# A change to a kernel

A Trainium2 kernel in Tile. Each change is traced through the code before it is run; then its result is given, and at the end why.

## The inputs

From the reference program:

~~~python
D_MODEL = 1024
BATCH = 1
SEQ = 1024
DEPTH = 1
ATT_HEADS = 8
ATT_HEAD_DIM = 64
ATT_WIDTH = ATT_HEADS * ATT_HEAD_DIM
ATT_PATTERNS = ((128, 1), (512, 4), (2048, 16))
ATT_BLOCK = 128
SSD_HEADS = 8
SSD_HEAD_DIM = 64
SSD_WIDTH = SSD_HEADS * SSD_HEAD_DIM
SSD_GROUPS = 2
SSD_STATE = 128
SSD_CHUNK = 128
SSD_CONV_CH = SSD_WIDTH + 2 * SSD_GROUPS * SSD_STATE
DT_MIN = 0.001
DT_MAX = 0.1
LRU_WIDTH = 512
LRU_BLOCKS = 8
LRU_BLOCK_W = LRU_WIDTH // LRU_BLOCKS
LRU_C = 8.0
CONV_WIDTH = 4
D_MIX = ATT_WIDTH + SSD_WIDTH + LRU_WIDTH
IN_COLS = 3 * ATT_WIDTH + SSD_WIDTH + SSD_CONV_CH + SSD_HEADS + 2 * LRU_WIDTH
D_FF = ((8 * D_MODEL + 3 * 256 - 1) // (3 * 256)) * 256
NORM_EPS = 1e-6
SSD_NORM_EPS = 1e-5
kernel_name = 'hybrid_dilated_attn_ssd_rglru_block'
~~~

The reference program's inputs, by name, type and shape:

~~~text
x: float32 [1, 1024, 1024]
norm_mix: float32 [1, 1024]
w_in: float32 [1, 1024, 4104]
ssd_conv_w: float32 [1, 4, 1024]
ssd_conv_b: float32 [1, 1024]
ssd_dt_bias: float32 [1, 8]
ssd_a_log: float32 [1, 8]
ssd_d: float32 [1, 8]
ssd_norm: float32 [1, 512]
lru_conv_w: float32 [1, 4, 512]
lru_conv_b: float32 [1, 512]
lru_wa: float32 [1, 8, 64, 64]
lru_ba: float32 [1, 512]
lru_wx: float32 [1, 8, 64, 64]
lru_bx: float32 [1, 512]
lru_lambda: float32 [1, 512]
w_out: float32 [1, 1536, 1024]
norm_ffn: float32 [1, 1024]
w_gate: float32 [1, 1024, 2816]
w_up: float32 [1, 1024, 2816]
w_down: float32 [1, 2816, 1024]
norm_final: float32 [1024]
~~~

## The kernel

This version passes the check below. Parts that the changes do not touch are left out, as marked.

~~~python
from contextlib import ExitStack
import concourse.bass as bass
import concourse.tile as tile
from concourse import mybir
from concourse._compat import with_exitstack
F32 = mybir.dt.float32
F32R = mybir.dt.float32r
AF = mybir.ActivationFunctionType
ALU = mybir.AluOpType
AX = mybir.AxisListType
PSUM = bass.MemoryType.PSUM
DRAM = bass.MemoryType.DRAM
P = 128
S = 1024
H2 = 512
KD = 8
NH = 8
NFF = 22
DEPTH = 2
NPOST = 7
NXB = 2
NATT = 1
GLAG = 2
PC = {}
# ... lines 25 to 29 left out
NPC = _o
@with_exitstack
def tile_hybrid_block(ctx: ExitStack, tc: tile.TileContext, xT, w_in, w_dt, w_out, w_gu, w_dn, lru_g, prm,
                      c_ident, c_tri, c_last, c_alibi, outT, probe=None, stop=None):
    nc = tc.nc
    V, A, G, T = nc.vector, nc.scalar, nc.gpsimd, nc.tensor
    dma = nc.sync.dma_start
    const = ctx.enter_context(tc.tile_pool(name="const", bufs=1))
    hp = ctx.enter_context(tc.tile_pool(name="hp", bufs=16))
    ep = ctx.enter_context(tc.tile_pool(name="ep", bufs=4))
    wp = ctx.enter_context(tc.tile_pool(name="wp", bufs=2))
    sm = ctx.enter_context(tc.tile_pool(name="sm", bufs=2))
    dr = ctx.enter_context(tc.tile_pool(name="dr", bufs=1, space=DRAM))
    pctx = ExitStack()
    psm = pctx.enter_context(tc.tile_pool(name="psl", bufs=3, space=PSUM))
    ps2 = pctx.enter_context(tc.tile_pool(name="ps2", bufs=2, space=PSUM))
    ps1 = pctx.enter_context(tc.tile_pool(name="ps1", bufs=1, space=PSUM))
    def slot(pool, tag, dt=F32, bufs=None):
        return pool.tile([P, S], dt, name=tag, tag=tag, bufs=bufs)
    def bank():
        return psm.tile([P, H2], F32, name="mm", tag="mm")
    def ev():
        return slot(ep, "e")
    def f(ap):
        return ap.bitcast(F32)
    def sub(eng, out, a, b):
        eng.tensor_tensor(out=out, in0=a, in1=b, op=ALU.subtract)
    def mul(eng, out, a, b):
        return eng.tensor_tensor(out=out, in0=a, in1=b, op=ALU.mult)
    def add(eng, out, a, b):
        return eng.tensor_tensor(out=out, in0=a, in1=b, op=ALU.add)
    def act(out, in_, func, **kw):
        return A.activation(out=out, in_=in_, func=func, **kw)
    def split(src, hi, lo, le=None):
        act(hi, src, AF.Copy)
        sub(le or V, lo, src, f(hi))
    def wload(src, pool=None, le=None):
        st = wp.tile([P, S], F32, name="wst", tag="wst", bufs=2)
        dma(out=st, in_=src)
        hi = (pool or wp).tile([P, S], F32R, name="whi", tag="whi", bufs=2)
        lo = (pool or wp).tile([P, S], F32R, name="wlo", tag="wlo", bufs=2)
        split(st, hi, lo, le or V)
        return hi, lo
    def proj_unit(ps, whi, wlo, ahi, alo, nk, half, ks=None):
        sl = slice(half * H2, half * H2 + H2)
        for k in ks or range(nk):
            ws = slice(k * P, k * P + P)
            for n, (w, a) in enumerate(((whi, ahi[k]), (whi, alo[k]), (wlo, ahi[k]))):
                T.matmul(ps, lhsT=w[:, ws], rhs=a[:, sl], start=(k == 0 and n == 0), stop=(k == nk - 1 and n == 2))
    pr = const.tile([P, NPC], F32, name="pr")
    def pc(name, i=0, n=1, rows=slice(0, P)):
        o, w = PC[name]
        return pr[rows, o + i:o + i + n]
    ident = const.tile([P, P], F32, name="ident")
    identr = const.tile([P, P], F32R, name="identr")
    tri = const.tile([P, P], F32, name="tri")
    elast = const.tile([P, P], F32, name="elast")
    ones = const.tile([P, P], F32, name="ones")
    rB = const.tile([P, S], F32, name="rB", tag="rB")
    rtok = const.tile([P, KD], F32, name="rtok")
    V.memset(ones, 1.0)
    eps = const.tile([P, 1], F32, name="eps")
    def rsqrt_small(out, sums, n, eps):
        w = out.shape[-1]
        v = sm.tile([P, 8], F32, name="rv", tag="rv")[:, :w]
        y = sm.tile([P, 8], F32, name="ry", tag="ry")[:, :w]
        V.tensor_scalar(out=v, in0=sums, scalar1=1.0 / n, scalar2=eps, op0=ALU.mult, op1=ALU.add)
        act(y, v, AF.Sqrt)
        V.reciprocal(out=out, in_=y)
        mul(V, y, out, out)
        mul(V, y, y, v)
        V.tensor_scalar(out=y, in0=y, scalar1=-0.5, scalar2=1.5, op0=ALU.mult, op1=ALU.add)
        return mul(V, out, out, y)
    pn_last, rn_last, sp_last = [None], [None], [None]
    def rnorm_small(sums, n, eps, pn_pool, tag="p1"):
        nb = sums[0].shape[-1] // P
        pn = pn_pool.tile([P, 8], F32, name=tag, tag=tag)[:, :nb]
        for tb in range(nb):
            for j, s in enumerate(sums):
                pn_last[0] = T.matmul(pn[:, tb:tb + 1], lhsT=s[:, tb * P:tb * P + P], rhs=ones[:, 0:1],
                                      start=(j == 0), stop=(j == len(sums) - 1))
        rn = sm.tile([P, 8], F32, name="rn", tag="rn")[:, :nb]
        rn_last[0] = rsqrt_small(rn, pn, n, eps)
        return rn
    def spread(pb, rn):
        w = rn.shape[-1]
        hi, lo = (sm.tile([P, 8], F32R, name=n, tag=n)[:, :w] for n in ("rnh", "rnl"))
        V.tensor_copy(hi, rn)
        sub(V, lo, rn, f(hi))
        for b in range(w):
            for r in (hi, lo):
                sp_last[0] = T.matmul(pb[:, b * P:b * P + P], lhsT=r[:, b:b + 1].broadcast_to([P, P]), rhs=identr,
                                      start=(r is hi), stop=(r is lo))
        return pb
    def rnorm(sums, n, eps, pool, pn_pool, tag="pb"):
        return spread(pool.tile([P, sums[0].shape[-1]], F32, name=tag, tag=tag), rnorm_small(sums, n, eps, pn_pool))
# ... lines 126 to 129 left out
    def in_proj_gen(chunk, dst, w=None):
        whi, wlo = w or wload(w_in[chunk])
        for hf in range(2):
            ps = bank()
            proj_unit(ps, whi, wlo, hhi, hlo, KD, hf)
            sl = slice(hf * H2, hf * H2 + H2)
            out_last[0] = mul(V, dst[:, sl], ps, rB[:, sl])
            yield
    def in_proj(chunk, dst):
        for _ in in_proj_gen(chunk, dst):
            pass
    with tc.tile_pool(name="np", bufs=2) as npool:
        sqs = []
        wdt = const.tile([P, KD, 40], F32R, name="wdt")
        V.memset(f(wdt), 0.0)
        wd = npool.tile([P, 64], F32, name="wd", tag="wd", bufs=1)
        p2t = [ps2.tile([P, S], F32, name="p2", tag="p2") for _ in range(2)]
# ... lines 147 to 149 left out
        def early(kk, which):
            ws = slice(kk * P, kk * P + P)
            for j in which:
                (whi, wlo), os = w01[j], outs[j]
                for n, (w, a) in enumerate(((whi, hhi[kk]), (whi, hlo[kk]), (wlo, hhi[kk]))):
                    for hf in range(2):
                        last_mm[0] = T.matmul(os[hf], lhsT=w[:, ws], rhs=a[:, hf * H2:hf * H2 + H2],
                                              start=(kk == 0 and n == 0), stop=(kk == KD - 1 and n == 2))
# ... lines 158 to 187 left out
        rn = rnorm_small(sqs[:1], 1024.0, 1e-6, ps1)
        V.tensor_copy(rtok, rn)
        early(KD - 1, (0, 1))
        for hf in range(2):
            pb = spread(ps1.tile([P, H2], F32, name="p1", tag="p1"), rn[:, 4 * hf:4 * hf + 4])
# ... lines 193 to 202 left out
    def softplus_small(dst, x, shape, neg=False):
        t = [sm.tile(shape, F32, name=f"sp{i}", tag=f"sp{i}", bufs=1) for i in range(5)]
# ... lines 205 to 207 left out
        V.tensor_scalar(out=d, in0=y, scalar1=2.0, scalar2=None, op0=ALU.add)
        V.reciprocal(out=d, in_=d)
        mul(V, w, y, d)
        mul(V, w2, w, w)
        V.tensor_scalar(out=q, in0=w2, scalar1=2.0 / 17.0, scalar2=2.0 / 15.0, op0=ALU.mult, op1=ALU.add)
# ... lines 213 to 216 left out
        V.tensor_scalar(out=d, in0=x, scalar1=(-1.0 if neg else 1.0), scalar2=0.0, op0=ALU.mult, op1=ALU.max)
        add(V, dst, d, q)
    def conv(y, x, wname, bname, c):
        act(y, x, AF.Identity, scale=pc(wname, 4 * c + 3), bias=pc(bname, c))
        for k in range(3):
            d = 3 - k
            V.scalar_tensor_tensor(out=y[:, d:], in0=x[:, :S - d], scalar=pc(wname, 4 * c + k), in1=y[:, d:],
                                   op0=ALU.mult, op1=ALU.add)
    yspill = dr.tile([8, P, S], F32, name="yspill")
    qkd = dr.tile([8, 2, P, S], F32R, name="qkd")
    vd = dr.tile([4, P, S], F32, name="vd")
    acd = dr.tile([NH, S], F32, name="acd")
    ssd_ctx = ExitStack()
    sp = ssd_ctx.enter_context(tc.tile_pool(name="sp", bufs=1))
    xs = sp.tile([P, 4, S], F32, name="xs")
    bct = sp.tile([P, 4, S], F32, name="bct")
    clam = const.tile([P, 4], F32, name="clam")
    with tc.issue_after(last_act.ins):
        softplus_small(clam, pc("lam", 0, 4), [P, 4], neg=True)
    V.tensor_scalar(out=clam, in0=clam, scalar1=-8.0, scalar2=None, op0=ALU.mult)
    with tc.tile_pool(name="lp", bufs=1) as lp:
# ... lines 238 to 245 left out
        def lru_front(c):
            xp, g = (xp0, g0) if c == 0 else (xp1 if c == 1 else ev(), slot(lp, "g", bufs=2))
            if c > 1:
                in_proj(28 + c, xp)
            if c > 0:
                in_proj(24 + c, g)
            xc = slot(lp, "xc", bufs=2)
            conv(xc, xp, "lcw", "lcb", c)
            return xc, g
        def xbc(c):
            xp = ev()
            in_proj(16 + c, xp)
            y = bct[:, c - 4, :] if c >= 4 else xs[:, c, :]
            conv(y, xp, "scw", "scb", c)
            act(y, y, AF.Silu)
        XB = [4, 5, 6, 7, 0, 1, 2, 3]
        fr = lru_front(0)
        for c in range(4):
# ... lines 264 to 272 left out
            for m, bname in ((0, "lba"), (1, "lbx")):
                t = slot(lp, "ri", bufs=2)
                pg = ps2.tile([P, S], F32, name="p2", tag="p2")
# ... lines 276 to 300 left out
    pd = ps2.tile([P, S], F32, name="p2", tag="p2")
    for hf in range(2):
        sl = slice(hf * H2, hf * H2 + H2)
# ... lines 304 to 312 left out
    pt = ps1.tile([P, 64], F32, name="p1", tag="p1")
    for c in range(8):
        T.transpose(pt[:, 8 * c:8 * c + 8], dtr[:, c * P:c * P + P], ident[0:8, 0:8])
    dt = const.tile([P, 8, NH], F32, name="dt")
# ... lines 317 to 319 left out
    ab = const.tile([P, 8], F32, name="ab")
    with tc.issue_after(last_act.ins):
        act(ab, pc("alog", 0, 8), AF.Exp)
    V.tensor_scalar(out=ab, in0=ab, scalar1=-1.0, scalar2=None, op0=ALU.mult)
    da = const.tile([P, 8, NH], F32, name="da")
    mul(V, da, dt, ab.unsqueeze(1).broadcast_to([P, 8, NH]))
    pa = ps1.tile([P, 64], F32, name="p1", tag="p1")
    T.matmul(pa, lhsT=tri, rhs=da.rearrange("p c h -> p (c h)"), start=True, stop=True)
    acs = const.tile([P, 8, NH], F32, name="acs")
    V.tensor_copy(acs.rearrange("p c h -> p (c h)"), pa)
    pl = ps1.tile([P, 64], F32, name="p1", tag="p1")
    T.matmul(pl, lhsT=elast, rhs=acs.rearrange("p c h -> p (c h)"), start=True, stop=True)
    dec = const.tile([P, 8, NH], F32, name="dec")
    cdec = const.tile([P, 8, NH], F32, name="cdec")
# ... lines 334 to 336 left out
    pat = ps2.tile([P, S], F32, name="p2", tag="p2")
    for c in range(8):
        T.transpose(pat[0:8, c * P:c * P + P], acs[:, c, :], ident)
    acT = sp.tile([NH, S], F32, name="acT")
# ... lines 341 to 349 left out
    def qkv_fill():
        for g in range(2):
# ... lines 352 to 368 left out
            for j in (2 * g, 2 * g + 4, 2 * g + 1, 2 * g + 5):
                t = ev()
                for hf, _ in enumerate(in_proj_gen(j, t)):
                    sl = slice(hf * H2, hf * H2 + H2)
                    hl = ep.tile([P, 2, H2], F32R, name="e", tag="e")
# ... lines 374 to 377 left out
    def paced(gen, after):
        with tc.issue_after(after.ins):
            next(gen, None)
    pctx = ExitStack()
    psm = pctx.enter_context(tc.tile_pool(name="psm", bufs=3, space=PSUM))
# ... lines 383 to 385 left out
    wk = wctx.enter_context(tc.tile_pool(name="wk", bufs=2))
    psw = wctx.enter_context(tc.tile_pool(name="psw", bufs=1, space=PSUM))
    prevf, prevs, acb = [None, None], [None, None], []
    def ssd_front(c, g):
        cs = slice(c * P, c * P + P)
        hs = slice(4 * g, 4 * g + 4)
        if g == 0:
            acb.append(wk.tile([P, NH, P], F32, name="acb", tag="acb"))
            dma(out=acb[-1], in_=acd[:, cs].unsqueeze(0).broadcast_to([P, NH, P]))
        bc = wk.tile([P, 2, 2, P], F32R, name="bc", tag="bc")
        split(bct[:, g::2, cs], bc[:, 0], bc[:, 1], G)
        pA = psw.tile([P, 512], F32, name="pA", tag="pA", bufs=1)
# ... lines 398 to 402 left out
        xd = wk.tile([P, 2, 4, 64], F32, name="xd", tag="xd")
        mul(V, xd[:, 0], pA[:, 0:256].rearrange("p (h d) -> p h d", h=4),
            dt[:, c, hs].unsqueeze(2).broadcast_to([P, 4, 64]))
        xds = wk.tile([P, 2, 4, 64], F32R, name="xds", tag="xds")
        split(xd[:, 0], xds[:, 0], xds[:, 1])
        gm = wk.tile([P, P], F32, name="gm", tag="gm")
# ... lines 409 to 412 left out
        if c < 7:
            bt = wk.tile([P, 2, P], F32R, name="bt", tag="bt")
            split(pA[:, 256:384], bt[:, 0], bt[:, 1])
            mul(G, xd[:, 1], xd[:, 0], dec[:, c, hs].unsqueeze(2).broadcast_to([P, 4, 64]))
            xws = wk.tile([P, 2, 256], F32R, name="xws", tag="xws")
            split(xd[:, 1].rearrange("p h d -> p (h d)"), xws[:, 0], xws[:, 1], G)
            pS = psw.tile([P, 256], F32, name="pS", tag="pS")
            for n, (w, a) in enumerate(((0, 0), (0, 1), (1, 0))):
                T.matmul(pS, lhsT=bt[:, w], rhs=xws[:, a], start=(n == 0), stop=(n == 2))
            nf = wk.tile([P, 4, 64], F32, name="nf", tag="nf", bufs=4)
# ... lines 423 to 429 left out
            prevs[g] = wk.tile([P, 2, 256], F32R, name="prevs", tag="prevs", bufs=4)
            split(nf.rearrange("p h d -> p (h d)"), prevs[g][:, 0], prevs[g][:, 1], G)
        return bc, xds, gm, prev
    def ssd_back(c, g, bc, xds, gm, prev):
        cs = slice(c * P, c * P + P)
        pB = acb[0][:, 4 * g:4 * g + 4, :]
        mt = wk.tile([P, 4, P], F32, name="mt", tag="mt")
# ... lines 437 to 441 left out
        if c > 0:
            yx = wk.tile([P, 2, 2, P], F32, name="yx", tag="yx")
# ... lines 444 to 446 left out
            pO = psw.tile([P, 2, P], F32, name="pO", tag="pO")
# ... lines 448 to 455 left out
        mh = wk.tile([P, 4, P], F32R, name="mh", tag="mh")
        ml = wk.tile([P, 4, P], F32R, name="ml", tag="ml")
        split(mt, mh, ml)
        pY = psw.tile([64, 4, P], F32, name="pY", tag="pY")
# ... lines 460 to 465 left out
    def gate_steps(g, zs):
        for p in (2 * g, 2 * g + 1):
            z = ev()
            yield from in_proj_gen(12 + p, z)
            zs.append(z)
    def gate_norm(g, zs):
# ... lines 472 to 476 left out
        rn = rnorm_small(zs[:1], 256.0, 1e-5, ps1)
        for hf in range(2):
            rg = spread(ps1.tile([P, H2], F32, name="p1", tag="p1"), rn[:, 4 * hf:4 * hf + 4])
# ... lines 480 to 490 left out
    for u, (c, g) in enumerate(units):
        nx = ssd_front(*units[u + 1]) if u + 1 < len(units) else None
        ssd_back(c, g, *fr)
        if g:
            acb.pop(0)
        fr = nx
        gates.append(gate[0])
        if u < GLAG:
            next(fill)
        else:
            paced(fill, gates[u - GLAG])
    wctx.close()
    ps1 = pctx.enter_context(tc.tile_pool(name="ps1b", bufs=4, space=PSUM))
    for g in range(2):
        zs = []
        for _ in gate_steps(g, zs):
            pass
        gate_norm(g, zs)
    next(fill)
    ssd_ctx.close()
    pctx.close()
    mm_ctx = ExitStack()
    psm = mm_ctx.enter_context(tc.tile_pool(name="psa_mm", bufs=2, space=PSUM))
    def to_y(src):
        hi, lo = slot(hp, "h", F32R), slot(hp, "h", F32R)
        split(src, hi, lo)
        return hi, lo
    x1 = []
    def load_x(n):
        t = slot(hp, "h")
        dma(out=t, in_=xT[n * P:n * P + P, :])
        x1.append(t)
    def load_y(m):
        ys = []
        for c in range(4):
            t = ev()
            dma(out=t, in_=yspill[4 * m + c])
            ys.append(to_y(t))
        return ys
    def out_proj(m, get, done=None):
        ys = get()
        for nn in range(4):
            if len(x1) < 8:
                load_x(2 * nn)
                load_x(2 * nn + 1)
            whi, wlo = wload(w_out[m, nn])
            for i in range(4):
                n, hf = 2 * nn + i // 2, i % 2
                o = (n % 2) * H2
                ps = bank()
                proj_unit(ps, whi[:, o:o + H2], wlo[:, o:o + H2], [y[0] for y in ys], [y[1] for y in ys], 4, hf)
                sl = slice(hf * H2, hf * H2 + H2)
                add(V, x1[n][:, sl], ps, x1[n][:, sl])
                if done and hf:
                    done(n)
                yield
    at_ctx = ExitStack()
    ap_ = at_ctx.enter_context(tc.tile_pool(name="ap", bufs=1))
    psa = at_ctx.enter_context(tc.tile_pool(name="psa", bufs=1, space=PSUM))
    att = ap_.tile([P, 4, S], F32, name="att")
    yatt = []
    vs = [None] * 4
    def load_v(p):
        vst = ev()
        dma(out=vst, in_=vd[p])
        vs[p] = []
        for j in range(4):
            t = ap_.tile([P, 2, 2, P], F32R, name="vs", tag="vs", bufs=5)
            vv = vst[:, j * 256:j * 256 + 256].rearrange("p (t h d) -> p t h d", t=2, h=2)
            act(t[:, :, :, 0:64], vv, AF.Copy)
            sub(V, t[:, :, :, 64:128], vv, f(t[:, :, :, 0:64]))
            vs[p].append(t)
    def load_qk(h):
        p, es = h // 2, slice(64 * (h % 2), 64 * (h % 2) + 64)
        qs, ks, kl = (slot(ap_, "qkl", F32R, bufs=6) for _ in range(3))
        for t, j, parts in ((ks, 4 + p, (0, 0)), (qs, p, (0, 1)), (kl, 4 + p, (1, 1))):
            for i, part in enumerate(parts):
                dma(out=f(t[64 * i:64 * i + 64, :]), in_=f(qkd[j, part, es, :]))
        tab = slot(ap_, "tab", bufs=2)
        dma(out=tab, in_=c_alibi[h])
        return qs, ks, kl, tab
    den = {}
    def att_scores(h, qq, qs, ks, kl, tab):
        pes = []
        if h % 2 == 0 and qq == 0:
            den[h // 2] = ap_.tile([P, 2, 8], F32, name="den", tag="den", bufs=2)
        for qi in range(2):
# ... lines 578 to 580 left out
            if qb < 4:
                pe = ap_.tile([P, H2], F32, name="pe2", tag="pe2", bufs=4)
            else:
                pe = slot(ap_, "pe4", bufs=4)
            mx = sm.tile([P, 2], F32, name="mx", tag="mx", bufs=6)
            last = None
            for k0 in range(0, nk, H2):
                kc = slice(k0, min(nk, k0 + H2))
                w = kc.stop - k0
                sc = psa.tile([P, H2], F32, name="sc", tag="sc", bufs=2)
                T.matmul(sc[:, :w], lhsT=qs[:, qc], rhs=ks[:, kc], start=True, stop=False)
                gate[0] = T.matmul(sc[:, :w], lhsT=qs[:, qc], rhs=kl[:, kc], start=False, stop=True)
                o = S - nk
                m = mx[:, 0:1] if k0 == 0 else mx[:, 1:2]
                V.tensor_tensor_reduce(out=pe[:, kc], in0=sc[:, :w], in1=tab[:, o + k0:o + kc.stop], scale=-0.125,
                                       scalar=(3.0e38 if k0 == 0 else last), op0=ALU.add, op1=ALU.min, accum_out=m)
                last = m
            act(pe[:, :nk], pe[:, :nk], AF.Exp, scale=-1.0, bias=last, accum_out=den[h // 2][:, h % 2, qb:qb + 1])
            pes.append(pe)
        if h % 2 and qq % 2:
            att_factors(h // 2, qq // 2)
        return pes
    rws = {}
    def att_factors(p, hf):
        rd = sm.tile([P, 2, 4], F32, name="rd", tag="rd")
        V.reciprocal(out=rd, in_=den[p][:, :, 4 * hf:4 * hf + 4])
        rw = ap_.tile([P, 4, 2, 64], F32, name="rw", tag="rw", bufs=2)
        act(rw, rd.rearrange("p e b -> p b e").unsqueeze(3).broadcast_to([P, 4, 2, 64]), AF.Copy)
        rws[p, hf] = rw.rearrange("p b e d -> p b (e d)")
    def att_divide(p, hf):
        rw = rws.pop((p, hf))
        pb = bank()
        for b in range(4):
            T.matmul(pb[:, b * P:b * P + P], lhsT=rw[:, b], rhs=ident,
                     start=True, stop=True)
        sl = slice(hf * H2, hf * H2 + H2)
        mul(V, att[:, p, sl], pb, att[:, p, sl])
    def att_values(h, qq, pes):
        p, hh = h // 2, h % 2
        es = slice(64 * hh, 64 * hh + 64)
        po = psa.tile([P, 256], F32, name="po", tag="po")
        nkb = 2 * qq + 2
        for k2 in range(qq + 1):
            pt = psa.tile([P, 2, 256], F32, name="pt", tag="pt", bufs=3)
            for j in range(2):
                kb = 2 * k2 + j
                for qi in range(2):
                    if kb <= 2 * qq + qi:
                        T.transpose(pt[:, j, qi * P:qi * P + P], pes[qi][:, kb * P:kb * P + P], ident)
            pth = ap_.tile([P, 2, 256], F32R, name="pth", tag="pth", bufs=4)
            ptl = ap_.tile([P, 2, 256], F32R, name="ptl", tag="ptl", bufs=4)
            if k2 < qq:
                split(pt, pth, ptl)
            else:
                split(pt[:, 0, :], pth[:, 0, :], ptl[:, 0, :])
                split(pt[:, 1, P:], pth[:, 1, P:], ptl[:, 1, P:])
            for j in range(2):
                kb = 2 * k2 + j
                q0 = P if kb == nkb - 1 else 0
                va, ph, plo = vs[p][k2][:, j, hh, :], pth[:, j, q0:], ptl[:, j, q0:]
                if kb == 0:
                    T.matmul(po, lhsT=va, rhs=ph, start=True, stop=False)
                T.matmul(po[0:64, q0:], lhsT=va[:, 0:64], rhs=plo, start=False, stop=False)
                if kb > 0:
                    T.matmul(po[:, q0:], lhsT=va, rhs=ph, start=False, stop=(kb == nkb - 1))
        ac = att[es, p, qq * 256:qq * 256 + 256]
        act(ac, po[64:128, :], AF.Copy)
        add(V, ac, po[0:64, :], ac)
        if h % 2 and qq % 2:
            att_divide(p, qq // 2)
    def out_fill(ys):
        yield from out_proj(1, lambda: ys)
        yield from out_proj(2, lambda: load_y(0))
    pend = []
    load_v(0)
    qk = load_qk(0)
    for _ in range(NPOST - NATT):
        next(fill, None)
    for h in range(NH):
        if h:
            if h % 2 == 0:
                load_v(h // 2)
            qk = load_qk(h)
        for qq in range(4):
            pes = att_scores(h, qq, *qk)
            if len(pend) == DEPTH:
                att_values(*pend.pop(0))
            pend.append((h, qq, pes))
            u = 4 * h + qq
            if u == NATT:
                fill = out_fill(load_y(1))
            else:
                for _ in range(1):
                    paced(fill, gate[0])
    att_values(*pend[0])
    for _ in fill:
        pass
    att_values(*pend[1])
    if probe:
        for p in range(4):
            probe(f"att{p}", att[:, p, :])
    yatt = [(slot(hp, "h", F32R), slot(hp, "h", F32R)) for _ in range(4)]
    for hf in range(2):
        sl = slice(hf * H2, hf * H2 + H2)
        for p, (hi, lo) in enumerate(yatt):
            split(att[:, p, sl], hi[:, sl], lo[:, sl])
    at_ctx.close()
    mm_ctx.close()
    psx = ctx.enter_context(tc.tile_pool(name="psx", bufs=2, space=PSUM))
    psm = ctx.enter_context(tc.tile_pool(name="psy", bufs=6, space=PSUM))
    fp = ctx.enter_context(tc.tile_pool(name="fp", bufs=1))
    def duo(pool, tag, dt=F32, bufs=None):
        return pool.tile([P, 2, H2], dt, name=tag, tag=tag, bufs=bufs)
    def combine_l(engs, s12, s34, l11, l12, l21, l22):
        e = iter(engs * 4)
        add(next(e), s12[:, 0], l21, l22)
        sub(next(e), s12[:, 1], s12[:, 0], l11)
        sub(next(e), s34[:, 0], l11, l21)
        sub(next(e), s34[:, 1], l12, s12[:, 1])
    def combine_r(engs, t12, t34, r11, r12, r21, r22):
        e = iter(engs * 4)
        sub(next(e), t12[:, 0], r12, r11)
        sub(next(e), t12[:, 1], r22, t12[:, 0])
        sub(next(e), t34[:, 0], r22, r12)
        sub(next(e), t34[:, 1], r21, t12[:, 1])
    x1d = dr.tile([8, P, S], F32, name="x1d")
    ssum2 = slot(fp, "ssum2")
    ops = [None] * 4
    xf = {}
    def finish(ps, n, hf):
        k = n % 4
        sl = slice(hf * H2, hf * H2 + H2)
        if hf == 0:
            xf[n] = ev()
            gs[n] = slot(fp, "t", bufs=4)
            if n < 4:
                ops[k] = [duo(fp, "A", F32R, bufs=19) if 7 * k + i < 19 else duo(hp, "h", F32R) for i in range(7)]
        x, g = xf[n][:, sl], gs[n][:, sl]
        add(V, x, ps, x1[n][:, sl])
        act(g, x, AF.Copy, scale=pc("g_ffn", n))
        def put(i, r):
            split(r, ops[k][i][:, 0], ops[k][i][:, 1])
        if hf == 0:
            put(0 if n < 4 else 1, g)
            return
        if n < 4:
            tt[0] = duo(fp, "t", bufs=4)
            sub(V, tt[0][:, 0], g, gs[n][:, :H2])
            put(4, tt[0][:, 0])
        else:
            a, b = gs[n - 4], gs[n]
            t12, t34 = tt[0], duo(fp, "t", bufs=4)
            sub(V, t12[:, 1], g, t12[:, 0])
            put(5, t12[:, 1])
            sub(V, t34[:, 1], b[:, :H2], t12[:, 1])
            put(3, t34[:, 1])
            put(2, g)
            sub(V, t34[:, 0], g, a[:, H2:])
            put(6, t34[:, 0])
        dma(out=x1d[n], in_=xf[n])
        if probe:
            probe(f"x1_{n}", xf[n])
    gs, tt = {}, [None]
    def squares():
        for n in range(8):
            sq = ssum2 if n == 0 else slot(fp, "g", bufs=2)
            dma(out=sq, in_=x1d[n])
            act(sq, sq, AF.Square)
            if n:
                add(V, ssum2, ssum2, sq)
    NP = NFF // 2
    last_mm, last_hi = [None], [None]
    def operand(src):
        o = duo(hp, "h", F32R)
        act(o[:, 0], src, AF.Copy)
        sub(V, o[:, 1], src, f(o[:, 0]))
        return o
    def pair_loads(src, j):
        a, b = slot(wp, "wst", bufs=2), slot(wp, "whi", bufs=2)
        dma(out=a, in_=src[j])
        dma(out=b, in_=src[j + NP])
        return a, b
    def att_proj():
        w = wload(w_out[0, 0])
        for nn in range(4):
            (whi, wlo), w = w, (wload(w_out[0, nn + 1]) if nn < 3 else None)
            for i in range(4):
                n, hf = nn + 4 * (i % 2), i // 2
                o = (i % 2) * H2
                ps = bank()
                proj_unit(ps, whi[:, o:o + H2], wlo[:, o:o + H2], [y[0] for y in yatt], [y[1] for y in yatt], 4, hf)
                finish(ps, n, hf)
            if nn == 2:
                a, b = pair_loads(w_gu[0], 0)
                first = a, b, [operand(t) for t in (a[:, :H2], a[:, H2:], b[:, H2:])]
        return first
    first = att_proj()
    sd = dr.tile([7, NP, P, H2], F32, name="sd")
    wdd = dr.tile([4, NP, P, H2], F32, name="wdd")
    def chain(ps, w, i, start, stop, ks=range(4)):
        for k in ks:
            ws = slice(k * P, k * P + P)
            for n, (wi, ai) in enumerate(((0, 0), (0, 1), (1, 0))):
                last_mm[0] = T.matmul(ps, lhsT=w[:, wi, ws], rhs=ops[k][i][:, ai], start=(start and k == 0 and n == 0),
                                      stop=(stop and k == 3 and n == 2), skip_group_check=not start)
    def product(j, m, ca, cb):
        a, b = pair_loads(w_gu[m], j) if j or m else first[:2]
        l11, l12, l21, l22 = a[:, :H2], a[:, H2:], b[:, :H2], b[:, H2:]
        s12, s34 = duo(fp, "t", bufs=4), duo(fp, "t", bufs=4)
        combine_l((G,), s12, s34, l11, l12, l21, l22)
        x = psx.tile([P, H2], F32, name="x", tag="x")
        c11, c12, c21, c22 = ca[:, :H2], ca[:, H2:], cb[:, :H2], cb[:, H2:]
        if j == 0 and m == 0:
            y, y2, s2 = bank(), bank(), operand(s12[:, 1])
            chain(x, first[2][0], 0, True, True)
            chain(y, first[2][1], 1, True, True)
            for ks in (range(3), range(3, 4)):
                chain(y2, first[2][2], 3, True, True, ks)
                if ks[0] == 0:
                    act(c11, x, AF.Copy)
                chain(x, s2, 5, False, True, ks)
        else:
            chain(x, operand(l11), 0, True, True)
            y = bank()
            chain(y, operand(l12), 1, True, True)
            y2 = None
        if y2 is None:
            act(c11, x, AF.Copy)
        add(V, c11, y, c11)
        if y2 is None:
            chain(x, operand(s12[:, 1]), 5, False, True)
        marks.append(last_mm[0])
        act(c12, x, AF.Copy)
        if y2 is None:
            y2 = bank()
            chain(y2, operand(l22), 3, True, True)
        chain(x, operand(s34[:, 0]), 6, False, True)
        marks.append(last_mm[0])
        last_hi[0] = act(c21, x, AF.Copy)
        sub(G, c12, c12, c21)
        add(V, c21, y2, c21)
        y = bank()
        chain(y, operand(s34[:, 1]), 2, True, True)
        chain(x, operand(s12[:, 0]), 4, False, True)
        marks.append(last_mm[0])
        act(c22, x, AF.Copy)
        add(G, c12, c12, c22)
        add(V, c12, y, c12)
    def down_weights(j):
        a, b = pair_loads(w_dn, j)
        s12, s34 = duo(fp, "t", bufs=4), duo(fp, "t", bufs=4)
        combine_l((V,), s12, s34, a[:, :H2], b[:, :H2], a[:, H2:], b[:, H2:])
        dma(out=wdd[0:2, j].rearrange("s p c -> p s c"), in_=s12)
        dma(out=wdd[2:4, j].rearrange("s p c -> p s c"), in_=s34)
    turn = [0]
    marks = []
    def chunks():
        turn[0] += 1
        return [slot(fp, "g", bufs=2) if turn[0] % 3 == 0 else ev() for _ in range(2)]
    for j in range(NP):
        ga, gb = chunks()
        product(j, 0, ga, gb)
        def gated():
            for g in (ga, gb):
                mul(V, g, g, r2)
                silu = act(g, g, AF.Silu)
                mul(G, g, g, r2)
            return silu
        if j == 0:
            squares()
        else:
            silu = gated()
        if j == NP - 1:
            with tc.issue_after(silu.ins):
                act(eps, ones[:, 0:1], AF.Sqrt)
        down_weights(j)
        ua, ub = chunks()
        product(j, 1, ua, ub)
        if j == 0:
            with tc.issue_after(marks[3].ins):
                rn2 = rnorm_small([ssum2], 1024.0, 1e-6, psm, tag="mm")
            r2 = const.tile([P, S], F32, name="r2", tag="rB")
            with tc.issue_after(marks[5].ins):
                for hf in range(2):
                    pb = spread(bank(), rn2[:, 4 * hf:4 * hf + 4])
                    act(r2[:, hf * H2:hf * H2 + H2], pb, AF.Copy)
            gated()
        mul(V, ga, ga, ua)
        mul(V, gb, gb, ub)
        t12, t34 = duo(wp, "wlo", bufs=2), duo(wp, "wlo", bufs=2)
        combine_r((V,), t12, t34, ga[:, :H2], ga[:, H2:], gb[:, :H2], gb[:, H2:])
        dma(out=sd[0, j], in_=ga[:, :H2])
        dma(out=sd[1:3, j].rearrange("s p c -> p s c"), in_=gb.rearrange("p (s c) -> p s c", s=2))
        dma(out=sd[3:5, j].rearrange("s p c -> p s c"), in_=t12)
        dma(out=sd[5:7, j].rearrange("s p c -> p s c"), in_=t34)
    S_OF = {1: lambda j: w_dn[j][:, :H2], 2: lambda j: w_dn[j + NP][:, :H2], 4: lambda j: w_dn[j + NP][:, H2:],
            5: lambda j: wdd[0, j], 6: lambda j: wdd[1, j], 7: lambda j: wdd[2, j], 3: lambda j: wdd[3, j]}
    T_OF = {1: 0, 2: 1, 3: 2, 5: 3, 6: 4, 7: 5, 4: 6}
    staged, begun, ends = [0], [], []
    def pair_operands(i, j, pool=hp, tag="h", bufs=None):
        st = duo(wp, ("wst", "whi", "wlo")[staged[0] % (2 if staged[0] < NP else 3)], bufs=2)
        staged[0] += 1
        dma(out=st[:, 0], in_=S_OF[i](j))
        dma(out=st[:, 1], in_=sd[T_OF[i], j])
        hi, lo = duo(pool, tag, F32R, bufs), duo(pool, tag, F32R, bufs)
        split(st, hi, lo)
        return hi, lo
    def deep(i, banks, start, stop=True, cols=slice(0, H2), held=None):
        for j, n in ([(j, n) for n in range(4) for j in range(NP)] if held else
                     [(j, n) for j in range(NP) for n in range(4)]):
            if held:
                hi, lo = held[j]
            elif n == 0:
                hi, lo = pair_operands(i, j)
            ws = slice(n * P, n * P + P)
            for m, (w, a) in enumerate(((hi, hi), (hi, lo), (lo, hi))):
                mm = T.matmul(banks[n][:, cols], lhsT=w[:, 0, ws], rhs=a[:, 1, cols],
                         start=(start and j == 0 and m == 0), stop=(stop and j == NP - 1 and m == 2), skip_group_check=not start)
            if held and j == NP - 1:
                ends.append(mm)
            elif n == 0:
                begun.append(mm)
    T1, T2 = slice(0, H2), slice(H2, S)
    def into(ps, n, cols, off=0):
        add(V, x1[n][:, cols], ps, x1[n][:, cols])
    def squares_of(o, w):
        hs = slice(o, o + w)
        sq0 = ssum2[:, hs]
        act(sq0, x1[0][:, hs], AF.Square)
        for n in range(1, 8):
            sq = ev()[:, :w]
            act(sq, x1[n][:, hs], AF.Square)
            if n < 7:
                add(V, sq0, sq0, sq)
        return [sq0, sq]
    def scaled(o, w, pb, m):
        hs = slice(o, o + w)
        for n in range(0, 8, m):
            t = (x1[n][:, hs].unsqueeze(1) if m == 1 else
                 slot(wp, "whi", bufs=2).rearrange("p (m w) -> p m w", w=w)[:, :m])
            for j in range(m):
                V.scalar_tensor_tensor(out=t[:, j], in0=x1[n + j][:, hs], scalar=pc("g_fin", n + j), in1=pb,
                                       op0=ALU.mult, op1=ALU.mult)
            dma(out=outT[n * P:(n + m) * P, hs].rearrange("(m p) t -> p m t", p=P), in_=t)
    xs4 = [psx.tile([P, H2], F32, name="x", tag="x") for _ in range(2)] + [bank() for _ in range(2)]
    with tc.issue_after(last_hi[0].ins):
        deep(1, xs4, True)
    x1 = []
    for n in range(8):
        t = slot(fp, "A", bufs=19)
        x1.append(t)
        if n < 4:
            with tc.issue_after(begun[2 + n].ins):
                dma(out=t, in_=x1d[n])
    for n in range(4):
        into(xs4[n], n, T1)
    ys = [bank() for _ in range(4)]
    deep(2, ys, True)
    for n in range(4, 8):
        with tc.issue_after(begun[NP + 2 * n - 7].ins):
            dma(out=x1[n], in_=x1d[n])
    for n in range(4):
        into(ys[n], n, T1)
    deep(6, xs4, False)
    for n in range(4):
        into(xs4[n], n, T2)
# ... lines 947 to 956 left out
    sqA = squares_of(0, H2)
    for n in range(4):
        into(ys[n], n, T2)
    def tail(xc, pn):
        v = sm.tile([P, 8], F32, name="rv", tag="rv")[:, :2]
        V.tensor_reduce(out=v, in_=pn.rearrange("p (t k) -> p t k", k=8), axis=AX.X, op=ALU.add)
        rn = sm.tile([P, 8], F32, name="rn", tag="rn")[:, :2]
        rsqrt_small(rn, v, 1024.0, 1e-6)
        pb = spread(bank()[:, :256], rn)
        act(r2[:, xc], pb, AF.Copy)
        for n in (6, 0, 2, 4):
            t = slot(wp, ("whi", "wlo")[n // 2 % 2], bufs=2).rearrange("p (m w) -> p m w", w=256)[:, :2]
            for m in (n, n + 1):
                if n == 6:
                    act(t[:, m - n], x1[m][:, xc], AF.Copy, scale=pc("g_fin", m))
                    mul(G, t[:, m - n], t[:, m - n], r2[:, xc])
                else:
                    V.scalar_tensor_tensor(out=t[:, m - n], in0=x1[m][:, xc], scalar=pc("g_fin", m), in1=pb,
                                           op0=ALU.mult, op1=ALU.mult)
            dma(out=outT[n * P:(n + 2) * P, xc].rearrange("(m p) t -> p m t", p=P), in_=t)
    held = [pair_operands(5, j, *((fp, "A", 19) if j < 5 else (hp, "h"))) for j in range(NP)]
    c0, c1 = slice(0, 256), slice(256, H2)
    deep(5, xs4, False, True, c0, held)
    with tc.issue_after(ends[0].ins):
        rn = rnorm_small(sqA, 1024.0, 1e-6, psm, tag="mm")
    with tc.issue_after(ends[2].ins):
        pb = spread(bank(), rn)
    for n in range(4):
        for m in (n + 4, n):
            add(V, x1[m][:, H2:768], xs4[n][:, c0], x1[m][:, H2:768])
    scaled(0, H2, pb, 1)
    sqB = squares_of(H2, 256)
    deep(5, xs4, False, True, c1, held)
    with tc.issue_after(ends[4].ins):
        rn = rnorm_small(sqB, 1024.0, 1e-6, psm, tag="mm")
    with tc.issue_after(ends[5].ins):
        pb = spread(bank()[:, :256], rn)
    scaled(H2, 256, pb, 4)
    xc = slice(768, S)
    pn = bank()[:, :16]
    for n in range(4):
        for m in (n + 4, n):
            add(V, x1[m][:, xc], xs4[n][:, c1], x1[m][:, xc])
            sq = ev()[:, :256]
            act(sq, x1[m][:, xc], AF.Square)
            for tb in range(2):
                T.matmul(pn[:, 8 * tb + m:8 * tb + m + 1], lhsT=sq[:, tb * P:tb * P + P], rhs=ones[:, 0:1],
                         start=True, stop=True)
    tail(xc, pn)
def _constants():
    import numpy as np
    ident = np.eye(P, dtype=np.float32)
    tri = np.triu(np.ones((P, P), np.float32))
    last = np.zeros((P, P), np.float32)
    last[P - 1, :] = 1.0
    d = np.arange(P)[:, None] + 7 * P - np.arange(S)[None, :]
# ... lines 1013 to 1027 left out
    w_out = a["w_out"][0].reshape(3, 4, P, 4, 2, P).transpose(0, 3, 2, 4, 1, 5).reshape(3, 4, P, S)
    w_oatt = a["w_out"][0].reshape(3, 4, P, 2, 4, P).transpose(0, 4, 2, 3, 1, 5).reshape(3, 4, P, S)[:1]
    w_out = np.concatenate([w_oatt, w_out[1:]])
# ... lines 1031 to 1035 left out
    def put(name, v):
        o, w = PC[name]
        prm[:, o:o + w] = v
    def chan(v):
        return v.reshape(-1, P).T
# ... lines 1041 to 1058 left out
def kernel(**inputs):
# ... lines 1060 to 1064 left out
    args = [nc.dram_tensor(k, v.shape, mybir.dt.from_np(v.dtype), kind="ExternalInput").ap()
            for k, v in arrays.items()]
    args.append(nc.dram_tensor("outT", (S, S), F32, kind="ExternalOutput").ap())
# ... lines 1068 to 1072 left out
~~~

## The check

Each version is built for the chip and then run in the instruction-level simulator with its race detector on. The run must end, and the outputs must be finite and agree with the reference within bounds. A version can fail by a data race, a semaphore race, a deadlock, NaN or inf, wrong values, a read of memory that it has not written, or a refusal by the build. The simulator fills memory that was never written with NaN and refuses most reads of bytes that still belong to an earlier tile. Tile gives a tile its slot at its first write; tiles of one tag take their slots in the order in which the code first writes them, while other ready work may be reordered; a deadlock over slots is found when the kernel is built.

## Change 1, to the kernel above

~~~diff
--- before.py
+++ after.py
@@ -53,7 +53,7 @@
     def f(ap):
         return ap.bitcast(F32)
     def sub(eng, out, a, b):
-        eng.tensor_tensor(out=out, in0=a, in1=b, op=ALU.subtract)
+        return eng.tensor_tensor(out=out, in0=a, in1=b, op=ALU.subtract)
     def mul(eng, out, a, b):
         return eng.tensor_tensor(out=out, in0=a, in1=b, op=ALU.mult)
     def add(eng, out, a, b):
@@ -62,7 +62,7 @@
         return A.activation(out=out, in_=in_, func=func, **kw)
     def split(src, hi, lo, le=None):
         act(hi, src, AF.Copy)
-        sub(le or V, lo, src, f(hi))
+        return sub(le or V, lo, src, f(hi))
     def wload(src, pool=None, le=None):
         st = wp.tile([P, S], F32, name="wst", tag="wst", bufs=2)
         dma(out=st, in_=src)
@@ -75,7 +75,9 @@
         for k in ks or range(nk):
             ws = slice(k * P, k * P + P)
             for n, (w, a) in enumerate(((whi, ahi[k]), (whi, alo[k]), (wlo, ahi[k]))):
-                T.matmul(ps, lhsT=w[:, ws], rhs=a[:, sl], start=(k == 0 and n == 0), stop=(k == nk - 1 and n == 2))
+                mm = T.matmul(ps, lhsT=w[:, ws], rhs=a[:, sl], start=(k == 0 and n == 0),
+                              stop=(k == nk - 1 and n == 2))
+        return mm
     pr = const.tile([P, NPC], F32, name="pr")
     def pc(name, i=0, n=1, rows=slice(0, P)):
         o, w = PC[name]
@@ -509,8 +511,7 @@
     next(fill)
     ssd_ctx.close()
     pctx.close()
-    mm_ctx = ExitStack()
-    psm = mm_ctx.enter_context(tc.tile_pool(name="psa_mm", bufs=2, space=PSUM))
+    psm = ctx.enter_context(tc.tile_pool(name="psa_mm", bufs=2, space=PSUM))
     def to_y(src):
         hi, lo = slot(hp, "h", F32R), slot(hp, "h", F32R)
         split(src, hi, lo)
@@ -607,20 +608,19 @@
         rw = ap_.tile([P, 4, 2, 64], F32, name="rw", tag="rw", bufs=2)
         act(rw, rd.rearrange("p e b -> p b e").unsqueeze(3).broadcast_to([P, 4, 2, 64]), AF.Copy)
         rws[p, hf] = rw.rearrange("p b e d -> p b (e d)")
-    def att_divide(p, hf):
+    def att_divide(p, hf, pb):
         rw = rws.pop((p, hf))
-        pb = bank()
         for b in range(4):
             T.matmul(pb[:, b * P:b * P + P], lhsT=rw[:, b], rhs=ident,
                      start=True, stop=True)
         sl = slice(hf * H2, hf * H2 + H2)
         mul(V, att[:, p, sl], pb, att[:, p, sl])
-    def att_values(h, qq, pes):
+    def att_values(h, qq, pes, between=None):
         p, hh = h // 2, h % 2
         es = slice(64 * hh, 64 * hh + 64)
         po = psa.tile([P, 256], F32, name="po", tag="po")
         nkb = 2 * qq + 2
-        for k2 in range(qq + 1):
+        def turned(k2):
             pt = psa.tile([P, 2, 256], F32, name="pt", tag="pt", bufs=3)
             for j in range(2):
                 kb = 2 * k2 + j
@@ -633,7 +633,9 @@
                 split(pt, pth, ptl)
             else:
                 split(pt[:, 0, :], pth[:, 0, :], ptl[:, 0, :])
-                split(pt[:, 1, P:], pth[:, 1, P:], ptl[:, 1, P:])
+                last_pt[0] = split(pt[:, 1, P:], pth[:, 1, P:], ptl[:, 1, P:])
+            return pth, ptl
+        def summed(k2, pth, ptl):
             for j in range(2):
                 kb = 2 * k2 + j
                 q0 = P if kb == nkb - 1 else 0
@@ -643,11 +645,20 @@
                 T.matmul(po[0:64, q0:], lhsT=va[:, 0:64], rhs=plo, start=False, stop=False)
                 if kb > 0:
                     T.matmul(po[:, q0:], lhsT=va, rhs=ph, start=False, stop=(kb == nkb - 1))
+        if between:
+            ts = [turned(k2) for k2 in range(qq + 1)]
+            with tc.issue_after(between().ins):
+                for k2, t in enumerate(ts):
+                    summed(k2, *t)
+        else:
+            for k2 in range(qq + 1):
+                summed(k2, *turned(k2))
         ac = att[es, p, qq * 256:qq * 256 + 256]
         act(ac, po[64:128, :], AF.Copy)
         add(V, ac, po[0:64, :], ac)
         if h % 2 and qq % 2:
-            att_divide(p, qq // 2)
+            att_divide(p, qq // 2, psa.tile([P, H2], F32, name="sc", tag="sc", bufs=2) if between else bank())
+    last_pt = [None]
     def out_fill(ys):
         yield from out_proj(1, lambda: ys)
         yield from out_proj(2, lambda: load_y(0))
@@ -672,22 +683,38 @@
             else:
                 for _ in range(1):
                     paced(fill, gate[0])
+    def att_unit(ps, w, i, hf):
+        o = i * H2
+        return proj_unit(ps, w[0][:, o:o + H2], w[1][:, o:o + H2], [y[0] for y in yatt], [y[1] for y in yatt], 4, hf)
     att_values(*pend[0])
     for _ in fill:
         pass
-    att_values(*pend[1])
+    yatt = [(slot(hp, "h", F32R), slot(hp, "h", F32R)) for _ in range(4)]
+    def to_yatt(hf):
+        sl = slice(hf * H2, hf * H2 + H2)
+        for p, (hi, lo) in enumerate(yatt):
+            split(att[:, p, sl], hi[:, sl], lo[:, sl])
+    first_w, first_ps = [None], []
+    def first_units():
+        to_yatt(0)
+        first_w[0] = wload(w_out[0, 0])
+        for i in range(2):
+            first_ps.append(bank())
+            last = att_unit(first_ps[i], first_w[0], i, 0)
+        return last
+    att_values(*pend[1], first_units)
     if probe:
         for p in range(4):
             probe(f"att{p}", att[:, p, :])
-    yatt = [(slot(hp, "h", F32R), slot(hp, "h", F32R)) for _ in range(4)]
-    for hf in range(2):
-        sl = slice(hf * H2, hf * H2 + H2)
-        for p, (hi, lo) in enumerate(yatt):
-            split(att[:, p, sl], hi[:, sl], lo[:, sl])
+    with tc.issue_after(last_pt[0].ins):
+        to_yatt(1)
     at_ctx.close()
-    mm_ctx.close()
     psx = ctx.enter_context(tc.tile_pool(name="psx", bufs=2, space=PSUM))
-    psm = ctx.enter_context(tc.tile_pool(name="psy", bufs=6, space=PSUM))
+    psy = ctx.enter_context(tc.tile_pool(name="psy", bufs=4, space=PSUM))
+    pools, turn_mm = [psm, psm, psy, psy, psy, psy], [2]
+    def bank():
+        turn_mm[0] += 1
+        return pools[(turn_mm[0] - 1) % 6].tile([P, H2], F32, name="mm", tag="mm")
     fp = ctx.enter_context(tc.tile_pool(name="fp", bufs=1))
     def duo(pool, tag, dt=F32, bufs=None):
         return pool.tile([P, 2, H2], dt, name=tag, tag=tag, bufs=bufs)
@@ -714,12 +741,15 @@
             xf[n] = ev()
             gs[n] = slot(fp, "t", bufs=4)
             if n < 4:
-                ops[k] = [duo(fp, "A", F32R, bufs=19) if 7 * k + i < 19 else duo(hp, "h", F32R) for i in range(7)]
+                ops[k] = [None] * 7
         x, g = xf[n][:, sl], gs[n][:, sl]
         add(V, x, ps, x1[n][:, sl])
         act(g, x, AF.Copy, scale=pc("g_ffn", n))
         def put(i, r):
-            split(r, ops[k][i][:, 0], ops[k][i][:, 1])
+            if ops[k][i] is None:
+                ops[k][i] = duo(fp, "A", F32R, bufs=19) if placed[0] < 19 else duo(hp, "h", F32R)
+                placed[0] += 1
+            last_put[0] = split(r, ops[k][i][:, 0], ops[k][i][:, 1])
         if hf == 0:
             put(0 if n < 4 else 1, g)
             return
@@ -740,7 +770,7 @@
         dma(out=x1d[n], in_=xf[n])
         if probe:
             probe(f"x1_{n}", xf[n])
-    gs, tt = {}, [None]
+    gs, tt, placed, last_put = {}, [None], [0], [None]
     def squares():
         for n in range(8):
             sq = ssum2 if n == 0 else slot(fp, "g", bufs=2)
@@ -761,14 +791,16 @@
         dma(out=b, in_=src[j + NP])
         return a, b
     def att_proj():
-        w = wload(w_out[0, 0])
+        w = first_w[0]
         for nn in range(4):
             (whi, wlo), w = w, (wload(w_out[0, nn + 1]) if nn < 3 else None)
             for i in range(4):
                 n, hf = nn + 4 * (i % 2), i // 2
-                o = (i % 2) * H2
-                ps = bank()
-                proj_unit(ps, whi[:, o:o + H2], wlo[:, o:o + H2], [y[0] for y in yatt], [y[1] for y in yatt], 4, hf)
+                if nn == 0 and i < 2:
+                    ps = first_ps[i]
+                else:
+                    ps = bank()
+                    att_unit(ps, (whi, wlo), i % 2, hf)
                 finish(ps, n, hf)
             if nn == 2:
                 a, b = pair_loads(w_gu[0], 0)
@@ -783,11 +815,18 @@
             for n, (wi, ai) in enumerate(((0, 0), (0, 1), (1, 0))):
                 last_mm[0] = T.matmul(ps, lhsT=w[:, wi, ws], rhs=ops[k][i][:, ai], start=(start and k == 0 and n == 0),
                                       stop=(stop and k == 3 and n == 2), skip_group_check=not start)
-    def product(j, m, ca, cb):
+    def product(j, m, ca, cb, hook=None):
         a, b = pair_loads(w_gu[m], j) if j or m else first[:2]
         l11, l12, l21, l22 = a[:, :H2], a[:, H2:], b[:, :H2], b[:, H2:]
         s12, s34 = duo(fp, "t", bufs=4), duo(fp, "t", bufs=4)
-        combine_l((G,), s12, s34, l11, l12, l21, l22)
+        if j or m:
+            combine_l((G,), s12, s34, l11, l12, l21, l22)
+        else:
+            add(V, s12[:, 0], l21, l22)
+            sub(V, s12[:, 1], s12[:, 0], l11)
+            with tc.issue_after(last_put[0].ins):
+                sub(V, s34[:, 0], l11, l21)
+                sub(V, s34[:, 1], l12, s12[:, 1])
         x = psx.tile([P, H2], F32, name="x", tag="x")
         c11, c12, c21, c22 = ca[:, :H2], ca[:, H2:], cb[:, :H2], cb[:, H2:]
         if j == 0 and m == 0:
@@ -810,6 +849,8 @@
         if y2 is None:
             chain(x, operand(s12[:, 1]), 5, False, True)
         marks.append(last_mm[0])
+        if hook:
+            hook()
         act(c12, x, AF.Copy)
         if y2 is None:
             y2 = bank()
@@ -837,34 +878,13 @@
     def chunks():
         turn[0] += 1
         return [slot(fp, "g", bufs=2) if turn[0] % 3 == 0 else ev() for _ in range(2)]
-    for j in range(NP):
-        ga, gb = chunks()
-        product(j, 0, ga, gb)
-        def gated():
-            for g in (ga, gb):
-                mul(V, g, g, r2)
-                silu = act(g, g, AF.Silu)
-                mul(G, g, g, r2)
-            return silu
-        if j == 0:
-            squares()
-        else:
-            silu = gated()
-        if j == NP - 1:
-            with tc.issue_after(silu.ins):
-                act(eps, ones[:, 0:1], AF.Sqrt)
-        down_weights(j)
-        ua, ub = chunks()
-        product(j, 1, ua, ub)
-        if j == 0:
-            with tc.issue_after(marks[3].ins):
-                rn2 = rnorm_small([ssum2], 1024.0, 1e-6, psm, tag="mm")
-            r2 = const.tile([P, S], F32, name="r2", tag="rB")
-            with tc.issue_after(marks[5].ins):
-                for hf in range(2):
-                    pb = spread(bank(), rn2[:, 4 * hf:4 * hf + 4])
-                    act(r2[:, hf * H2:hf * H2 + H2], pb, AF.Copy)
-            gated()
+    def gated(ga, gb):
+        for g in (ga, gb):
+            mul(V, g, g, r2[0])
+            silu = act(g, g, AF.Silu)
+            mul(G, g, g, r2[0])
+        return silu
+    def to_down(j, ga, gb, ua, ub):
         mul(V, ga, ga, ua)
         mul(V, gb, gb, ub)
         t12, t34 = duo(wp, "wlo", bufs=2), duo(wp, "wlo", bufs=2)
@@ -873,6 +893,37 @@
         dma(out=sd[1:3, j].rearrange("s p c -> p s c"), in_=gb.rearrange("p (s c) -> p s c", s=2))
         dma(out=sd[3:5, j].rearrange("s p c -> p s c"), in_=t12)
         dma(out=sd[5:7, j].rearrange("s p c -> p s c"), in_=t34)
+    r2, late = [None], [None]
+    def factor():
+        r2[0] = const.tile([P, S], F32, name="r2", tag="rB")
+        with tc.issue_after(marks[6].ins):
+            for hf in range(2):
+                pb = spread(bank(), late[0][:, 4 * hf:4 * hf + 4])
+                act(r2[0][:, hf * H2:hf * H2 + H2], pb, AF.Copy)
+        gated(*held0[:2])
+        to_down(0, *held0)
+    for j in range(NP):
+        ga, gb = chunks()
+        product(j, 0, ga, gb, factor if j == 1 else None)
+        if j == 0:
+            with tc.issue_after(marks[1].ins):
+                squares()
+                down_weights(j)
+        else:
+            silu = gated(ga, gb)
+            if j == NP - 1:
+                with tc.issue_after(silu.ins):
+                    act(eps, ones[:, 0:1], AF.Sqrt)
+            down_weights(j)
+        ua, ub = chunks()
+        product(j, 1, ua, ub)
+        if j == 0:
+            with tc.issue_after(marks[4].ins):
+                late[0] = rnorm_small([ssum2], 1024.0, 1e-6, psy, tag="mm")
+            held0 = ga, gb, ua, ub
+        else:
+            to_down(j, ga, gb, ua, ub)
+    r2 = r2[0]
     S_OF = {1: lambda j: w_dn[j][:, :H2], 2: lambda j: w_dn[j + NP][:, :H2], 4: lambda j: w_dn[j + NP][:, H2:],
             5: lambda j: wdd[0, j], 6: lambda j: wdd[1, j], 7: lambda j: wdd[2, j], 3: lambda j: wdd[3, j]}
     T_OF = {1: 0, 2: 1, 3: 2, 5: 3, 6: 4, 7: 5, 4: 6}
@@ -922,7 +973,9 @@
                 V.scalar_tensor_tensor(out=t[:, j], in0=x1[n + j][:, hs], scalar=pc("g_fin", n + j), in1=pb,
                                        op0=ALU.mult, op1=ALU.mult)
             dma(out=outT[n * P:(n + m) * P, hs].rearrange("(m p) t -> p m t", p=P), in_=t)
-    xs4 = [psx.tile([P, H2], F32, name="x", tag="x") for _ in range(2)] + [bank() for _ in range(2)]
+    xs4 = [psx.tile([P, H2], F32, name="x", tag="x") for _ in range(2)] + \
+        [psm.tile([P, H2], F32, name="mm", tag="mm") for _ in range(2)]
+    pools[:] = [psy] * 6
     with tc.issue_after(last_hi[0].ins):
         deep(1, xs4, True)
     x1 = []
@@ -978,7 +1031,7 @@
     c0, c1 = slice(0, 256), slice(256, H2)
     deep(5, xs4, False, True, c0, held)
     with tc.issue_after(ends[0].ins):
-        rn = rnorm_small(sqA, 1024.0, 1e-6, psm, tag="mm")
+        rn = rnorm_small(sqA, 1024.0, 1e-6, psy, tag="mm")
     with tc.issue_after(ends[2].ins):
         pb = spread(bank(), rn)
     for n in range(4):
@@ -988,7 +1041,7 @@
     sqB = squares_of(H2, 256)
     deep(5, xs4, False, True, c1, held)
     with tc.issue_after(ends[4].ins):
-        rn = rnorm_small(sqB, 1024.0, 1e-6, psm, tag="mm")
+        rn = rnorm_small(sqB, 1024.0, 1e-6, psy, tag="mm")
     with tc.issue_after(ends[5].ins):
         pb = spread(bank()[:, :256], rn)
     scaled(H2, 256, pb, 4)
~~~

### Trace

1. The hunks, in order.
 - `sub` and `split` return the subtract instruction; `proj_unit` returns its last matmul.
 - `psm` ("psa_mm", 2 banks) moves from `mm_ctx` to `ctx`.
 - `att_divide` takes its bank as an argument; `att_values` is split into `turned` and `summed`, with `between`, `last_pt` and an "sc" bank for the last divide.
 - `yatt` (hp "h", 8 slots) is filled one half at a time; `first_units` runs two projection units into both `psm` banks before the last `summed`.
 - `psy` shrinks from 6 to 4 banks; `bank` is rebound to rotate over `pools`.
 - `ops` tiles are made at first use (`placed`); `last_put` is kept.
 - `att_proj` takes `first_w` and `first_ps`; the first `product` combines on VectorE.
 - `hook`, `factor`, `to_down` and `held0` move the j=0 gating into product(1,0).
 - `xs4` takes `psm` directly, then `pools[:] = [psy] * 6`; three `rnorm_small` calls use `psy`.

2. PSUM totals. During attention: `psm` 2, "sc" 2, "po" 1, "pt" 3, which is 8. After `at_ctx.close()`: `psm` 2, `psx` 2, `psy` 4, again 8. The Trainium skill's PSUM page gives 8 banks of 2 KiB per partition, so it fits exactly. `psm` opens before `at_ctx` and outlives it, so closing stays nested.

3. Is att half 0 complete when `to_yatt(0)` reads it? With DEPTH=2 the leftovers are `pend[0]` = (7,2) and `pend[1]` = (7,3). Half 0 of p=3 needs `att_divide(3, 0)`, called from `att_values(7,1)`, which was popped when (7,3) was pushed. p=0..2 are older. So columns 0 to 511 are final. The call (7,3) writes columns 768 to 1023 and its divide touches 512 to 1023, both after `to_yatt(0)` in code. Closed.

4. Slots for `yatt`: "h" has 16. x1 holds 8, and the eight tiles of `load_y(0)` hold the rest until `out_proj(2, ...)` has read them. `for _ in fill` exhausts the generator before `yatt` is first written, so those readers are already traced and none waits on `yatt`.

5. Can the last `att_values` lock up? For qq=3 `ts` keeps four pth and four ptl alive; both tags have `bufs=4`. The three of (7,2) are released by its own `summed`, earlier in code. "pt" has 3 slots, and each is released by its splits, which need no `summed`. `po` is first written in `summed`, after (7,2)'s reads. The edge goes from the po matmuls to the last matmul of `first_units`; that one needs yatt half 0, one `wload`, and two `psm` banks whose earlier readers are the adds of `out_proj` and the mul of `att_divide`. None needs `summed(7,3)`. No cycle.

6. Both `psm` banks stay taken by `first_ps` until `finish`. Does anything call the old `bank()` in between? The last divide has `between` set and takes "sc", whose earlier users were read by `tensor_tensor_reduce`. The next call is in `att_proj`, after the rebinding, where `turn_mm[0]` is 2, so the first four go to `psy`. By the first `psm` turn (nn=1, i=2) `finish(first_ps[0..1], ...)` has been traced. Closed.

7. Indices of the early units: `att_unit(first_ps[i], first_w[0], i, 0)` uses o = 0 and 512, half 0. In `att_proj`, nn=0 and i<2 give n = 0 and 4, hf=0, the same units the old loop computed with `o = (i % 2) * H2`. `yatt` half 1 is written by `to_yatt(1)` after the divide in code and first read at i=2. `last_pt[0]` is set at k2=qq, before its use, and is a VectorE instruction that depends on none of the writes behind it.

8. Lazy `ops`. The put order per nn is 0, 1, 4, 5, 3, 2, 6. nn=0 and nn=1 take 14 "A" slots, nn=2 takes five "A" and two "h", nn=3 takes seven "h". That is 19 and 9, as before. Every index 0 to 6 is put exactly once per k, so `chain` never meets `None`.
 On "h": after nn=2 six x1 tiles are free (0, 4, 1, 5, 2, 6); two ops and three `first` operands take five. nn=3's put(0) takes the sixth. Does put(1) starve? It waits for x1[3], read by the add of n=3, hf=1, which depends on matmuls and on x's existing slot, not on put(1). After nn=3's matmuls yatt frees eight more. It resolves.

9. First `product` on VectorE: the four expressions equal `combine_l`. Tag "t" (4 slots) holds gs[3], gs[7], tt, t34; s12 and s34 wait for those. The s34 subtractions follow `last_put[0]`, the split of put(6), which comes earlier in code and reads t34. No backward edge appears. All operands are SBUF tiles.

10. Marks: each product appends three. `marks[1]` exists after product(0,0); it is a matmul, while `squares` and `down_weights` trace none, so that block adds no edge. `marks[4]` exists after product(0,1). In product(1,0) the first append is index 6, and `hook()` comes right after it, so `marks[6]` is present.

11. Does postponing j=0 run out of slots? chunks: turn 1 and turn 2 take all four "e" slots; turn 3 (j=1 ga, gb) takes the two "g" slots. `squares` cycles "g" earlier and needs nothing of product(1,0). `factor` runs `gated` and `to_down(0)` inside product(1,0), so the "e" slots return before turn 4. `r2[0]` is made in the hook, before `gated` for j=1; `late[0]` lives in "rn" (2 slots) with no allocation between.

12. Banks around `factor`: calls 16 to 18 are product(0,0), 19 to 21 product(0,1), then pn from `psy`, 22 is y of product(1,0), 23 and 24 are the two spreads, 25 and 26 follow. The psy order is 20, 21, pn, 22, 23; 23 reuses the slot of 20, read by `add(V, c21, y2, c21)` in product(0,1). 24 in `psm` follows 18 and 19, both read. The open accumulator x sits in `psx`, so the spread's `start` clears another bank. The PSUM page confines that clearing to the output's own bank.

13. Tail: `xs4` takes two `psx` and two `psm`; `ys` takes the four `psy`, formerly the four left of six. `rnorm_small` then draws on `psy` after `into(ys[n], n, T2)` released them. Lines 947 to 956 are left out and no claim is made about them. `r2 = r2[0]` rebinds after the last `gated` and `factor` call; `tail` slices the tile. `sd[..., 0]` is written later but still ahead of every `deep` read in code, so the DRAM dependency is drawn.

14. Weighing: no printed line gives an unwritten read, a slot cycle or changed arithmetic. The riskiest new access is `to_yatt(0)` reading att before the last `att_values` finishes; it is closed by `att_divide` of half 0 being called from (7,1). The remaining risk is the tight "h" and "pth" counts. The forecast is a pass.

Verdict before the run: it passes the check (chance of passing: 87 in 100).

### Result

The version passed the check. It also gave the right result on a Trainium2 chip.

## Why change 1 passed

A near version deadlocked:

~~~text
DeadlockException: Deadlock detected!
Tile wlo_11184 (needed by I-11185, InstDMACopy from kernel.py::934) is waiting for a slot of tag 'wlo' (without tag= or offset=, a tile's tag is its name) of pool 'wp' (bufs=2); all of that tag's slots are held by wlo_11066, wlo_11127.
Tile mm_10910 (needed by I-10921, InstMatmult from kernel.py::948) is waiting for a slot of tag 'mm' (without tag= or offset=, a tile's tag is its name) of pool 'psa_mm' (bufs=2); all of that tag's slots are held by mm_10249, mm_10250.
[cut]
~~~

From that version to this one:

~~~diff
--- before.py
+++ after.py
@@ -974,5 +974,7 @@
                                        op0=ALU.mult, op1=ALU.mult)
             dma(out=outT[n * P:(n + m) * P, hs].rearrange("(m p) t -> p m t", p=P), in_=t)
-    xs4 = [psx.tile([P, H2], F32, name="x", tag="x") for _ in range(2)] + [bank() for _ in range(2)]
+    xs4 = [psx.tile([P, H2], F32, name="x", tag="x") for _ in range(2)] + \
+        [psm.tile([P, H2], F32, name="mm", tag="mm") for _ in range(2)]
+    pools[:] = [psy] * 6
     with tc.issue_after(last_hi[0].ins):
         deep(1, xs4, True)
~~~

The tightest place is the down phase. The two "mm" tiles of `xs4` stay live from `deep(1, xs4, True)` to the adds after `deep(5, xs4, ...)`.

Recounting `bank()` from `turn_mm` = 2: `att_proj` takes indices 2 to 15, the products and the two spreads of `factor` 16 to 83. In the near version `xs4` would then take 84 and 85; both are 0 and 1 modulo 6, so `psm`. `ys` takes 86 to 89, all `psy`. The next call, 90, returns to `psm`, whose two slots `xs4` still holds.

The message fits: a matmul's tile waits on pool 'psa_mm', bufs=2, held by mm_10249 and mm_10250, likely the two tiles of `xs4`. The call that made mm_10910 is probably in the left-out lines after `into(xs4[n], n, T2)`. The `wlo` wait is likely a consequence: operand staging stops behind the stuck matmuls.

Here `xs4` names `psm` directly, the same banks, so the deciding line is `pools[:] = [psy] * 6`: every later `bank()` draws on the four `psy` slots, none of which `xs4` holds. The rule comes from the code and the message: a rotating allocator must not return to a pool whose slots are all held by long-lived tiles whose last reads come behind the new tile's own work.

The trace in hindsight. The forecast was right, but the closest risk was not closed. Step 13 places `xs4` in `psm` and `ys` in the four `psy` banks, which the count confirms. It never asks where the next `bank()` would go or what `pools[:] = [psy] * 6` prevents, and it sets the left-out lines aside, where the next banks are likely taken. Steps 5, 8 and 12 recount correctly: four `pth` slots, 19 "A" and 9 "h", call 23 reusing the slot of 20. The result settles the doubts on the "h" and `pth` counts and the `to_yatt(0)` read. Step 14's choice of that read as the riskiest is not what broke nearby.

To carry over. When an allocator rotates over several PSUM pools, count its calls up to any tile held across a whole phase, then check that later calls cannot land in the pool whose slots that tile occupies.
